# A change to a kernel

A Trainium2 kernel in raw Bass for eight cores. Each change is traced through the code before it is run; then its result is given, and at the end why.

## The inputs

From the reference program:

~~~python
D_MODEL = 1024
BATCH = 8
SEQ = 2048
DEPTH = 1
DEC_BATCH = 128
DEC_SEQ = 4
PLE_DIM = 256
D_SG = D_MODEL
SG_HEADS = 4
SG_HEAD_DIM = D_SG // SG_HEADS
CHUNK = 128
D_LRU = D_MODEL
LRU_BLOCKS = 8
LRU_BLOCK_DIM = D_LRU // LRU_BLOCKS
CONV_WIDTH = 4
LRU_C = 8.0
EPS = 1e-6
D_IN = 3 * D_SG + 2 * D_LRU
def setup_inputs(seed: int = 0) -> dict:
    key = jax.random.key(seed)
    ks = jax.random.split(key, 32)
    f32 = jnp.float32
    def nrm(k, shape, scale):
        return jax.random.normal(k, shape, f32) * scale
    a0 = jax.random.uniform(ks[20], (DEPTH, D_LRU), f32, 0.9, 0.999)
    s0 = a0 ** (1.0 / LRU_C)
    lru_lambda = jnp.log(s0) - jnp.log1p(-s0)
    return {
        'x_prompt': nrm(ks[0], (BATCH, SEQ, D_MODEL), 1.0),
        'x_sample': nrm(ks[1], (DEC_BATCH, DEC_SEQ, D_MODEL), 1.0),
        'p_prompt': nrm(ks[2], (DEPTH, BATCH, SEQ, PLE_DIM), 1.0),
        'p_sample': nrm(ks[3], (DEPTH, DEC_BATCH, DEC_SEQ, PLE_DIM), 1.0),
        'state_conv': nrm(ks[4], (DEPTH, DEC_BATCH, CONV_WIDTH - 1, D_LRU), 1.0),
        'state_lru': nrm(ks[5], (DEPTH, DEC_BATCH, D_LRU), 0.5),
        'norm_pre': 1.0 + nrm(ks[6], (DEPTH, D_MODEL), 0.05),
        'w_in': nrm(ks[7], (DEPTH, D_MODEL, D_IN), D_MODEL ** -0.5),
        'sg_norm': 1.0 + nrm(ks[8], (DEPTH, D_SG), 0.05),
        'sg_w': nrm(ks[9], (DEPTH, SG_HEADS, CHUNK, CHUNK), 0.5 * CHUNK ** -0.5),
        'sg_b': 1.0 + nrm(ks[10], (DEPTH, SG_HEADS, CHUNK), 0.05),
        'conv_w': nrm(ks[11], (DEPTH, CONV_WIDTH, D_LRU), CONV_WIDTH ** -0.5),
        'conv_b': nrm(ks[12], (DEPTH, D_LRU), 0.02),
        'lru_wa': nrm(ks[13], (DEPTH, LRU_BLOCKS, LRU_BLOCK_DIM, LRU_BLOCK_DIM), LRU_BLOCK_DIM ** -0.5),
        'lru_ba': nrm(ks[14], (DEPTH, D_LRU), 0.02),
        'lru_wx': nrm(ks[15], (DEPTH, LRU_BLOCKS, LRU_BLOCK_DIM, LRU_BLOCK_DIM), LRU_BLOCK_DIM ** -0.5),
        'lru_bx': nrm(ks[16], (DEPTH, D_LRU), 0.02),
        'lru_lambda': lru_lambda,
        'w_branch_sg': nrm(ks[17], (DEPTH, D_SG, D_MODEL), D_SG ** -0.5),
        'w_branch_lru': nrm(ks[18], (DEPTH, D_LRU, D_MODEL), D_LRU ** -0.5),
        'w_merge': nrm(ks[19], (DEPTH, D_MODEL, 2 * D_MODEL), D_MODEL ** -0.5),
        'b_merge': nrm(ks[21], (DEPTH, 2 * D_MODEL), 0.02),
        'w_out': nrm(ks[22], (DEPTH, D_MODEL, D_MODEL), D_MODEL ** -0.5),
        'norm_post': 1.0 + nrm(ks[23], (DEPTH, D_MODEL), 0.05),
        'w_ple': nrm(ks[24], (DEPTH, PLE_DIM, D_MODEL), PLE_DIM ** -0.5),
        'w_ple_gate': nrm(ks[25], (DEPTH, D_MODEL, D_MODEL), D_MODEL ** -0.5),
        'b_ple_gate': nrm(ks[26], (DEPTH, D_MODEL), 0.02),
    }
~~~

## The kernel

This version passes the check below. Parts that the changes do not touch are left out, as marked.

~~~python
import contextlib
import numpy as np
import concourse.bass as bass
import concourse.mybir as mybir
from concourse.bass_utils import run_bass_kernel_spmd
F32 = mybir.dt.float32
BF16 = mybir.dt.bfloat16
AF = mybir.ActivationFunctionType
ALU = mybir.AluOpType
NCORES = 8
D = 1024
KC = 8
TPR = 2048
NSQ = 16
TSM = 64
NTOK = TPR + TSM
PLE = 256
EPS = 1e-6
NT = 17
# ... lines 20 to 22 left out
LAG = 7
NX = 7
V0, B0, C0, O0 = 0, 8, 40, 72
def rows(t):
    return 128 if t < 16 else 64
# ... lines 28 to 30 left out
def v_step(j):
    out = []
    if 1 <= j <= NT:
        out.append((0, j - 1))
    if 1 + LAG <= j <= NT + LAG:
        out.append((1, j - 1 - LAG))
    return out
NSTEP = NT + LAG + 1
V_NO = {hv: n for n, hv in enumerate(x for j in range(NSTEP) for x in v_step(j))}
def bank_plan():
    banks, before, last = {}, {}, {}
    def take(key, bs):
        banks[key] = bs
        before[key] = [last[b] for b in bs if b in last]
        before[key] = list(dict.fromkeys(before[key]))
# ... lines 46 to 82 left out
def build_nc():
# ... lines 84 to 100 left out
    norm_pre = din("norm_pre", [1, D])
    sg_norm = din("sg_norm", [1, D])
    norm_post = din("norm_post", [1, D])
    yout = dout("yout", [NTOK, D])
# ... lines 105 to 107 left out
    chunkv_o = dout("chunkv", [TSM, D])
    with contextlib.ExitStack() as es:
        def sb(name, shape, dt):
            return es.enter_context(nc.sbuf_tensor(name, list(shape), dt))
        def sem(name):
            return es.enter_context(nc.semaphore(name))
        hT = sb("hT", [128, KC, NTOK], BF16)
        zy = sb("zy", [128, KC, NT * 128], BF16)
        ylru = sb("ylru", [128, KC, NTOK], BF16)
        mg = sb("mg", [128, KC, NTOK], BF16)
        ring = sb("ring", [128, NRING, KC, 128], BF16)
        S = sb("S", [128, 8192], F32)
# ... lines 120 to 124 left out
        ones_b = sb("ones_b", [128, 128], BF16)
# ... lines 126 to 132 left out
        WTs = sb("WTs", [64, 4, 64], BF16)
        bias2 = sb("bias2", [128, 1792], BF16)
        h0T = sb("h0T", [128, 8, 16], F32)
        fin_p = sb("fin_p", [128, KC, 4], F32)
        smalls = sb("smalls", [128, 64], F32)
# ... lines 138 to 144 stand in the diff
        d_r = [sem(f"d_r{i}") for i in range(NRING)]
        d_o = sem("d_o")
        d_wab = sem("d_wab")
        d_pT = sem("d_pT")
        d_wpl = sem("d_wpl")
        d_npost = sem("d_npost")
        d_wg = [sem(f"d_wg{i}") for i in range(2)]
        d_x1T = [sem(f"d_x1T{i}") for i in range(3)]
        d_out = sem("d_out")
        d_y = [sem(f"d_y{i}") for i in range(3)]
# ... lines 155 to 160 left out
        act_nrm = sem("act_nrm")
# ... lines 162 to 172 left out
        dve_msv = sem("dve_msv")
        pool_rsv = sem("pool_rsv")
# ... lines 175 to 228 left out
        pe_G = sem("pe_G")
        pe_P = sem("pe_P")
        act_sso = sem("act_sso")
        act_x1b = sem("act_x1b")
        act_tgt = sem("act_tgt")
        dve_mso = sem("dve_mso")
        pool_rso = sem("pool_rso")
        dve_x1s = sem("dve_x1s")
        dve_x1 = sem("dve_x1")
        dve_gp = sem("dve_gp")
        dve_y = sem("dve_y")
# ... lines 240 to 257 left out
        norms = S[0:1, 4096:6144]
# ... lines 259 to 284 left out
        pT = S[:, 4096:6208].bitcast(BF16).rearrange("p (j t) -> p j t", j=2)
        wpl = S[:, 6208:7232].bitcast(BF16).rearrange("p (j n) -> p j n", j=2)
        npost = smp[:, 0:1024]
        wg = halves(hT, 0, 8192).rearrange("p (s k n) -> p s k n", s=8, k=KC)
# ... lines 289 to 291 left out
        def x1T(t): return halves(zy, 22528 + (t % 3) * 2048, 1024).rearrange("p (k t) -> p k t", k=KC)
        def tgt(t): return words(ylru, (t % 2) * 4096, 1024)
        junk_o = halves(ylru, 20480, 1024)
        def yv(t): return words(ylru, 8192 + (t % 3) * 4096, 1024)
# ... lines 296 to 304 left out
        bghi = bias2[:, 768:1792]
        def q4(ap): return ap.rearrange("p (q t) -> p q t", t=4)
        def q5(ap): return ap.rearrange("p (q t) -> p q t", t=5)
        def c5(ap): return ap.rearrange("p (c q t) -> p c q t", c=8, t=5)
        def c4(ap): return ap.rearrange("p c (q t) -> p c q t", t=4)
        def pair(key):
            b = BANKS[key][0]
# ... lines 312 to 317 stand in the diff
        def so(t): return 48 + 3 * (t % 3)
        def wait_hT(te, t):
            te.wait_ge(dve_hT if t % 2 else act_hT, t // 2 + 1)
        def wait_empty(te, key):
            for old in BEFORE[key]:
                if old == "ris":
                    te.wait_ge(act_ris, 1)
                elif old[0] == "v":
                    te.wait_ge(dve_nv, V_NO[old[1:]] + 1)
                elif old[0] == "T":
# ... lines 328 to 332 left out
        def tensor_engine():
            te = nc.tensor
            mm = te.matmul
            def wait_chunk(i):
                te.wait_ge(d_r[i % NRING], 16 * (i // NRING + 1))
            def transposes(t):
                n = rows(t)
                b = BANKS[("T", t)][0]
                wait_empty(te, ("T", t))
                te.wait_ge(dve_xn, t + 1)
                for k in range(KC):
                    i = te.transpose(bankT(b)[:, k, 0:n], xn(t)[0:n, k * 128:(k + 1) * 128], ident[0:n, 0:n])
                i.then_inc(pe_T, 1)
            def v_half(half, t):
                n = rows(t)
                b = BANKS[("v", half, t)][0]
                if t == 0:
                    for s in range(4):
                        wait_chunk(4 * half + s)
                wait_empty(te, ("v", half, t))
                wait_hT(te, t)
                for k in range(KC):
                    i = mm(psA[0:n, b, :].rearrange("p (s t) -> p s t", s=4), lhsT=hT[:, k, t * 128:t * 128 + n],
                           rhs=ring[:, 4 * half:4 * half + 4, k, :], start=(k == 0), stop=(k == KC - 1))
                i.then_inc(pe_v, 1)
            def proj(key, i, src, done):
# ... lines 359 to 362 left out
                for h in range(2):
                    c0 = l0(u) + h * 512
                    for k in range(KC):
                        m = mm(psA[:, BANKS[key][h], :], lhsT=ring[:, i % NRING, k, :], rhs=src[:, k, c0:c0 + 512],
# ... lines 367 to 369 left out
            def proj_s(b, j, i, src):
                for k in range(KC):
                    m = mm(psA[:, b, j * 64:(j + 1) * 64], lhsT=ring[:, i % NRING, k, :], rhs=src[:, k, TPR:NTOK],
                           start=(k == 0), stop=(k == KC - 1))
                return m
            def spatial(u):
                c, head = u // 2, u // 4
                wait_empty(te, ("s", u))
                for h in range(2):
                    b = BANKS[("s", u)][h]
                    mm(psA[:, b, :].rearrange("p (j t) -> p j t", j=4), lhsT=ones_b[:],
                       rhs=bhi[:, head:head + 1, :].broadcast_to([128, 4, 128]), start=True, stop=False, skip_group_check=True)
                    for j in range(4):
                        t = (l0(u) + h * 512) // 128 + j
                        i = mm(psA[:, b, j * 128:(j + 1) * 128], lhsT=zy[:, c, t * 128:(t + 1) * 128], rhs=WT[:, head, :],
                               start=False, stop=True, skip_group_check=True)
                i.then_inc(pe_s, 1)
            def gates_ri(u):
                c = u // 2
                te.wait_ge(dve_xcb, u + 1)
                for key, w, done in ((("r", u), 0, pe_r), (("i", u), 1, pe_i)):
                    wait_empty(te, key)
                    for h in range(2):
                        i = mm(psA[:, BANKS[key][h], :], lhsT=wab[:, w, c, :], rhs=xcb(u)[:, h * 512:(h + 1) * 512], start=True, stop=True)
                    i.then_inc(done, 1)
            def samples(c):
# ... lines 396 to 398 left out
                for j, kind in enumerate(("xl", "gl", "u", "g")):
                    proj_s(b, j, chunk(kind, c), hT)
                mm(psA[:, b, 256:320], lhsT=ones_b[:], rhs=bshi[:, head, :], start=True, stop=False)
                mm(psA[:, b, 256:320], lhsT=zy[0:64, c, 2048:2176], rhs=WTs[:, head, :], start=False, stop=True).then_inc(pe_sm, 1)
            def warm_up(n):
                for i in range(n):
                    mm(psA[:, 1, :].rearrange("p (j t) -> p j t", j=4), lhsT=ident[:], rhs=ident[:, None, :].broadcast_to([128, 4, 128]),
# ... lines 406 to 431 stand in the diff
            for c in range(KC):
                a, b = 2 * c, 2 * c + 1
                proj(("xl", a), chunk("xl", c), hT, pe_xl)
                proj(("xl", b), chunk("xl", c), hT, pe_xl)
                proj(("u", a), chunk("u", c), hT, None)
                if c == 0:
                    te.wait_ge(dve_nv, 2 * NT)
# ... lines 439 to 462 left out
            for c in range(KC):
# ... lines 464 to 474 left out
                if c == 0:
                    wait_empty(te, "ris")
                    te.wait_ge(dve_xcbs, 1)
                    for w in range(2):
                        for cc in range(KC):
                            i = mm(psA[:, BANKS["ris"][w], cc * 64:(cc + 1) * 64], lhsT=wab[:, w, cc, :], rhs=xcb_s[:, cc * 64:(cc + 1) * 64],
# ... lines 481 to 490 left out
            def out_proj(t):
                n = rows(t)
                if t < 2:
                    wait_empty(te, ("O", t))
                else:
                    te.wait_ge(dve_x1s, t - 1)
# ... lines 497 to 503 left out
                for hf in range(2):
                    for k in range(KC):
                        i = mm(psA[0:n, pair_o(t) + hf, :].rearrange("p (s t) -> p s t", s=4), lhsT=mg[:, k, t * 128:t * 128 + n],
                               rhs=ring[:, o0 + 4 * hf:o0 + 4 * hf + 4, k, :], start=(k == 0), stop=(k == KC - 1))
                i.then_inc(pe_o, 1)
            def gate(t):
# ... lines 510 to 527 stand in the diff
                for hf in range(2):
                    if t == 0 and hf == 0:
# ... lines 530 to 539 stand in the diff
            out_proj(2)
            ple(0)
            out_proj(3)
            for t in range(NT - 1):
                gate(t)
                if t:
                    ple(t)
                if t + 4 < NT:
                    out_proj(t + 4)
            ple(NT - 1)
            gate(NT - 1)
# ... lines 551 to 558 stand in the diff
                n = rows(t)
                act(out=junk_x(t)[0:n, :], in_=xt(t)[0:n, :], func=AF.Square,
                    accum_out=smalls[0:n, sx(t):sx(t) + 1])._wait_ge(d_x[t % NX], 16 * (t // NX + 1)).then_inc(act_ssx, 1)
            def copy_hT(t):
                n = rows(t)
                b = BANKS[("T", t)][0]
                act(out=hT[:, :, t * 128:t * 128 + n], in_=bankT(b)[:, :, 0:n], func=AF.Copy)._wait_ge(pe_T, t + 1).then_inc(act_hT, 1)
            def square_v(half, t):
                n = rows(t)
                no = V_NO[(half, t)]
                b = BANKS[("v", half, t)][0]
                se.wait_ge(pe_v, no + 1)
                for hh in range(2):
                    act(out=junk_v(no)[0:n, hh * 256:(hh + 1) * 256], in_=psA[0:n, b, hh * 256:(hh + 1) * 256], func=AF.Square,
                        accum_out=smalls[0:n, sv(no) + hh:sv(no) + hh + 1]).then_inc(act_ssv, 1)
            def setup():
                se.wait_ge(d_pv, 16)
                act(out=cct[:, 0:8], in_=pv[:, 56:64], func=AF.Exp, scale=-1.0).then_inc(act_cct, 1)
                act(out=cct[:, 8:16], in_=cct[:, 0:8], func=AF.Ln, bias=1.0)._wait_ge(act_cct, 1).then_inc(act_cct, 1)
            act(out=junk_x(3)[:, 0:2], in_=nhalf[:], func=AF.Square)._wait_ge(dve_const, 1)
            square_x(0)
            act(out=npre, in_=psA[:, 2:4, :].rearrange("p a b -> p (a b)"), func=AF.Copy)._wait_ge(pe_nrm, 1).then_inc(act_nrm, 1)
            act(out=nsg, in_=psA[:, 4:6, :].rearrange("p a b -> p (a b)"), func=AF.Copy)._wait_ge(pe_nrm, 2).then_inc(act_nrm, 1)
            square_x(1)
# ... lines 583 to 596 stand in the diff
                c = u // 2
                if u >= 2:
                    se.wait_ge(dve_ysg, u - 1)
                act(out=xlb(u)[:, 3:1027], in_=pair(("xl", u)), func=AF.Copy)._wait_ge(pe_xl, u + 1)
                i = act(out=xc(u), in_=pair(("xl", u)), func=AF.Identity, scale=CW(3, c), bias=CB(c))
# ... lines 602 to 604 left out
            def copy_s(u):
                if u % 2 == 0:
                    se.wait_ge(dve_halo, u // 2 + 1)
                se.wait_ge(dve_conv, 3 * u + 3)
                act(out=xlb(u)[:, 3:1027], in_=pair(("s", u)), func=AF.Copy)._wait_ge(pe_s, u + 1).then_inc(act_s, 1)
            def exp_a(u):
                c = u // 2
                act(out=ab(u), in_=ab(u), func=AF.Exp, scale=SA(c), bias=SA(c))._wait_ge(act_r, u + 1).then_inc(act_a, 1)
            def square_a(u):
                if u >= 2:
                    se.wait_ge(dve_ylru, u - 1)
                act(out=wb(u), in_=ab(u), func=AF.Square)._wait_ge(act_a, u + 1).then_inc(act_sq, 1)
            def mult(u):
                act(out=wb(u), in_=wb(u), func=AF.Sqrt, scale=-0.25, bias=0.25)._wait_ge(act_sq, u + 1).then_inc(act_mult, 1)
            def silu_gl(u):
                if u >= 3:
                    se.wait_ge(dve_ylru, u - 2)
                act(out=p_(u), in_=pair(("gl", u)), func=AF.Silu)._wait_ge(pe_gl, u + 1).then_inc(act_gl, 1)
            def tanh_ri(u):
                c = u // 2
                if u >= 3:
                    se.wait_ge(dve_scan, u - 2)
                act(out=ab(u), in_=pair(("r", u)), func=AF.Tanh, scale=0.5, bias=HBA(c))._wait_ge(pe_r, u + 1).then_inc(act_r, 1)
                act(out=bt(u), in_=pair(("i", u)), func=AF.Tanh, scale=0.5, bias=HBX(c))._wait_ge(pe_i, u + 1).then_inc(act_i, 1)
            def silu_g(u):
                if u:
                    se.wait_ge(dve_ysg, u)
                act(out=sgv, in_=pair(("g", u)), func=AF.Silu)._wait_ge(pe_g, u + 1).then_inc(act_g, 1)
            def samples(c):
                b = BANKS[("sm", c)][0]
                ps = psA[:, b, 0:320].rearrange("p (j t) -> p j t", j=5)
                if c:
                    se.wait_ge(dve_ysgs, c)
# ... lines 638 to 640 left out
            se.wait_ge(dve_set, 7)
# ... lines 642 to 669 left out
            def tanh_m(v):
                c = v // 2
                if v >= 2:
                    se.wait_ge(dve_mg, v - 1)
                elif v == 1:
                    se.wait_ge(dve_scan, NU - 1)
                act(out=ta(v), in_=pair(("ma", v)), func=AF.Tanh, scale=0.5, bias=HBMA(c))._wait_ge(pe_ma, v + 1).then_inc(act_ma, 1)
                act(out=tb(v), in_=pair(("mb", v)), func=AF.Tanh, scale=0.5, bias=HBMB(c))._wait_ge(pe_mb, v + 1).then_inc(act_mb, 1)
            def sample_gates(c):
                b = BANKS[("smg", c)][0]
                if c == 0:
                    se.wait_ge(dve_ylru, NU)
                if c >= 2:
                    se.wait_ge(dve_mgs, c - 1)
                act(out=tsg[:, c % 2, 0, :], in_=psA[:, b, 0:64], func=AF.Tanh, scale=0.5, bias=HBMA(c))._wait_ge(pe_smg, c + 1)
                act(out=tsg[:, c % 2, 1, :], in_=psA[:, b, 64:128], func=AF.Tanh, scale=0.5, bias=HBMB(c)).then_inc(act_smg, 1)
            def sample_recurrence():
                b = BANKS["ris"][0]
                se.wait_ge(pe_ris, 1)
                se.wait_ge(dve_a5, 1)
                for c in range(KC):
                    act(out=tr_s[:, c, :], in_=psA[:, b, c * 64:(c + 1) * 64], func=AF.Tanh, scale=0.5, bias=HBA(c))
                    i = act(out=ti_s[:, c, :], in_=psA[:, b + 1, c * 64:(c + 1) * 64], func=AF.Tanh, scale=0.5, bias=HBX(c))
                i.then_inc(act_ris, 1)
                se.wait_ge(act_ris, 1)
                for c in range(KC):
                    i = act(out=c5(a5)[:, c, :, 1:5], in_=q4(tr_s[:, c, :]), func=AF.Exp, scale=SA(c), bias=SA(c))
                i.then_inc(act_ws, 1)
                act(out=q4(w_s), in_=q5(a5)[:, :, 1:5], func=AF.Square)._wait_ge(act_ws, 1).then_inc(act_ws, 1)
                act(out=w_s, in_=w_s, func=AF.Sqrt, scale=-0.25, bias=0.25)._wait_ge(act_ws, 2).then_inc(act_ws, 1)
# ... lines 700 to 705 left out
            def square_o(t):
                n = rows(t)
                se.wait_ge(pe_o, t + 1)
                if t:
                    se.wait_ge(act_sso, t)
                o2 = psA[0:n, pair_o(t):pair_o(t) + 2, :].rearrange("p a b -> p (a b)")
                act(out=junk_o[0:n, :], in_=o2, func=AF.Square, accum_out=smalls[0:n, so(t):so(t) + 1]).then_inc(act_sso, 1)
            def cast_x1(t):
                n = rows(t)
                if t >= 3:
                    se.wait_ge(d_x1T[t % 3], 16 * (t // 3))
                act(out=x1b(t)[0:n, :], in_=x1(t)[0:n, :], func=AF.Copy)._wait_ge(dve_x1, t + 1).then_inc(act_x1b, 1)
            def tanh_g(t):
# ... lines 719 to 725 stand in the diff
            cast_x1(0)
            cast_x1(1)
            for t in range(NT - 1):
                if t + 2 < NT:
                    square_o(t + 2)
# ... lines 731 to 739 stand in the diff
            tsc = ve.tensor_scalar
            tt = ve.tensor_tensor
            copy = ve.tensor_copy
            ve.memset(nhalf[:], -0.5)
            ve.memset(one_f[:], 1.0)
            ve.memset(ones_b[:], 1.0).then_inc(dve_const, 1)
            ve.memset(bias2[:], 0.0).then_inc(dve_zero, 1)
            def ms_x(t):
                n = rows(t)
                c0 = sx(t)
                tsc(out=smalls[0:n, c0 + 1:c0 + 2], in0=smalls[0:n, c0:c0 + 1], scalar1=1.0 / D, scalar2=EPS, op0=ALU.mult,
                    op1=ALU.add)._wait_ge(act_ssx, t + 1).then_inc(dve_msx, 1)
            def norm_x(t):
                n = rows(t)
                if t == 0:
                    ve.wait_ge(act_nrm, 1)
                if t >= 3:
                    ve.wait_ge(pe_T, t - 2)
                stt(out=xn(t)[0:n, :], in0=xt(t)[0:n, :], scalar=smalls[0:n, sx(t) + 2:sx(t) + 3], in1=npre[0:n, :], op0=ALU.mult,
                    op1=ALU.mult)._wait_ge(pool_rsx, t + 1).then_inc(dve_xn, 1)
            def copy_hT(t):
                n = rows(t)
                b = BANKS[("T", t)][0]
                copy(out=hT[:, :, t * 128:t * 128 + n], in_=bankT(b)[:, :, 0:n])._wait_ge(pe_T, t + 1).then_inc(dve_hT, 1)
            def ms_v(half, t):
                n = rows(t)
                no = V_NO[(half, t)]
                c0 = sv(no)
                tsc(out=smalls[0:n, c0 + 2:c0 + 4], in0=smalls[0:n, c0:c0 + 2], scalar1=1.0 / 256, scalar2=EPS, op0=ALU.mult,
                    op1=ALU.add)._wait_ge(act_ssv, 2 * no + 2).then_inc(dve_msv, 1)
            def norm_v(half, t):
                n = rows(t)
                no = V_NO[(half, t)]
                b = BANKS[("v", half, t)][0]
                if no == 0:
                    ve.wait_ge(act_nrm, 2)
                ve.wait_ge(pool_rsv, no + 1)
                for hh in range(2):
                    ch = half * 4 + hh * 2
                    if t < 16:
                        dst = zy[0:n, ch:ch + 2, t * 128:(t + 1) * 128]
                    else:
                        dst = zf[0:n, ch * 128:(ch + 2) * 128].rearrange("p (c t) -> p c t", c=2)
                    i = stt(out=dst, in0=psA[0:n, b, hh * 256:(hh + 1) * 256].rearrange("p (c t) -> p c t", c=2),
                            scalar=smalls[0:n, sv(no) + 4 + hh:sv(no) + 5 + hh],
                            in1=nsg[0:n, ch * 128:(ch + 2) * 128].rearrange("p (c t) -> p c t", c=2), op0=ALU.mult, op1=ALU.mult)
                i.then_inc(dve_nv, 1)
                if t == 16:
                    copy(out=zy[0:n, half * 4:half * 4 + 4, 2048:2176],
                         in_=zf[0:n, half * 512:(half + 1) * 512].rearrange("p (c t) -> p c t", c=4))._wait_ge(dve_nv, no + 1).then_inc(dve_zs, 1)
            def setup_rows():
                ve.wait_ge(d_rows, 16)
                ve.wait_ge(pool_mask, 3)
                ve.wait_ge(dve_zero, 1)
                copy(out=bias2[0:2, :], in_=rows_f[0:2, :]).then_inc(dve_set, 1)
                copy(out=rows_t[0:2, :], in_=bias2[0:2, :])._wait_ge(dve_set, 1).then_inc(dve_set, 1)
                stt(out=bias2[0:2, :], in0=rows_t[0:2, :], scalar=negm[:, 0:1], in1=rows_f[0:2, :], op0=ALU.mult, op1=ALU.add)._wait_ge(dve_set, 2).then_inc(dve_set, 1)
                ve.memset(xlb(0)[:, 0:3], 0.0)._wait_ge(dve_set, 3).then_inc(dve_set, 1)
            def setup():
                ve.wait_ge(d_small, 16 * 4)
                ve.wait_ge(pool_mask, 5)
                copy(out=WT[:], in_=sgw_f).then_inc(dve_set, 1)
                copy(out=WTs[:], in_=sgws_f[0:64]).then_inc(dve_set, 1)
                copy(out=xls7[:, :, :, 0:3], in_=sconvT.rearrange("p (c q j) -> p c q j", c=8, j=3))
                ve.wait_ge(act_cct, 2)
# ... lines 805 to 829 stand in the diff
                c = u // 2
                for j in range(3):
                    if u % 2 and j == 1:
                        times_u(u - 1)
                    i = stt(out=xc(u), in0=xlb(u)[:, j:j + 1024], scalar=CW(j, c), in1=xc(u), op0=ALU.mult, op1=ALU.add)
# ... lines 835 to 839 left out
                if u >= 2:
                    ve.wait_ge(pe_i, u - 1)
                copy(out=xcb(u), in_=xc(u))._wait_ge(dve_conv, 3 * u + 3).then_inc(dve_xcb, 1)
            def halo(u):
# ... lines 844 to 846 left out
                ve.wait_ge(dve_halo, c + 1)
            def times_u(u):
                tt(out=xlb(u)[:, 3:1027], in0=xlb(u)[:, 3:1027], in1=pair(("u", u)), op=ALU.mult)._wait_ge(act_s, u + 1).then_inc(dve_us, 1)
            def recur(u):
                c = u // 2
                ve.wait_ge(act_mult, u + 1)
                tt(out=bt(u), in0=wb(u), in1=bt(u), op=ALU.mult)._wait_ge(dve_ix, u + 1).then_inc(dve_bt, 1)
                init = 0.0 if u % 2 == 0 else wb(u - 1)[:, 1023:1024]
                ve.tensor_tensor_scan(out=wb(u), data0=ab(u), data1=bt(u), initial=init, op0=ALU.mult,
                                      op1=ALU.add)._wait_ge(dve_bt, u + 1).then_inc(dve_scan, 1)
                if u == 4:
                    ve.wait_ge(d_out, 16)
                tt(out=ylru[:, c, l0(u):l0(u) + 1024], in0=wb(u), in1=p_(u), op=ALU.mult)._wait_ge(dve_scan, u + 1).then_inc(dve_ylru, 1)
                if u % 2:
                    copy(out=fin_p[:, c, 3:4], in_=wb(u)[:, 1023:1024]).then_inc(dve_fin, 1)
            def gate_x(u):
                stt(out=bt(u), in0=bt(u), scalar=1.0, in1=xc(u), op0=ALU.add, op1=ALU.mult)._wait_ge(act_i, u + 1).then_inc(dve_ix, 1)
            def gated(u):
                c = u // 2
                ve.wait_ge(dve_us, u + 1)
                tt(out=zy[:, c, l0(u):l0(u) + 1024], in0=xlb(u)[:, 3:1027], in1=sgv, op=ALU.mult)._wait_ge(act_g, u + 1).then_inc(dve_ysg, 1)
            def samples(c):
                b = BANKS[("sm", c)][0]
                ps = psA[:, b, 0:320].rearrange("p (j t) -> p j t", j=5)
                tt(out=us_s[:], in0=sg_s[:], in1=ps[:, 2, :], op=ALU.mult)._wait_ge(act_sm, c + 1).then_inc(dve_sms, 1)
                tt(out=zy[:, c, TPR:NTOK], in0=us_s[:], in1=ps[:, 4, :], op=ALU.mult)._wait_ge(dve_sms, c + 1).then_inc(dve_ysgs, 1)
# ... lines 873 to 888 left out
            ve.memset(a5, 0.0).then_inc(dve_a5, 1)
            for c in range(KC):
                tsc(out=q4(xc_s[:, c, :]), in0=xls7[:, c, :, 3:7], scalar1=CW(3, c), scalar2=CB(c), op0=ALU.mult, op1=ALU.add).then_inc(dve_convs, 1)
            for j in range(3):
                ve.wait_ge(dve_convs, 8 * (j + 1))
                for c in range(KC):
                    stt(out=q4(xc_s[:, c, :]), in0=xls7[:, c, :, j:j + 4], scalar=CW(j, c), in1=q4(xc_s[:, c, :]), op0=ALU.mult,
                        op1=ALU.add).then_inc(dve_convs, 1)
# ... lines 897 to 899 left out
            def branch_a(v):
                ve.wait_ge(act_ma, v + 1)
                stt(out=ta(v), in0=ta(v), scalar=1.0, in1=pair(("bA", v)), op0=ALU.add, op1=ALU.mult)._wait_ge(pe_bA, v + 1).then_inc(dve_t1, 1)
            def branch_b(v):
                c = v // 2
                if v == 4:
                    ve.wait_ge(d_out, 64)
                stt(out=tb(v), in0=tb(v), scalar=1.0, in1=pair(("bB", v)), op0=ALU.add, op1=ALU.mult)._wait_ge(pe_bB, v + 1).then_inc(dve_t2, 1)
                tt(out=mg[:, c, l0(v):l0(v) + 1024], in0=ta(v), in1=tb(v), op=ALU.add)._wait_ge(dve_t2, v + 1).then_inc(dve_mg, 1)
            def sample_recurrence():
                ve.wait_ge(act_ris, 1)
                flat = xc_s.rearrange("p c t -> p (c t)")
                ti = ti_s.rearrange("p c t -> p (c t)")
                stt(out=ti, in0=ti, scalar=1.0, in1=flat, op0=ALU.add, op1=ALU.mult).then_inc(dve_rs, 1)
                copy(out=q5(bt5)[:, :, 0], in_=h0T[:].rearrange("p c q -> p (c q)"))
                ve.wait_ge(act_ws, 3)
                tt(out=q5(bt5)[:, :, 1:5], in0=q4(w_s), in1=q4(ti), op=ALU.mult)._wait_ge(dve_rs, 1).then_inc(dve_rs, 1)
                ve.tensor_tensor_scan(out=h5, data0=a5, data1=bt5, initial=0.0, op0=ALU.mult, op1=ALU.add)._wait_ge(dve_rs, 2).then_inc(dve_rs, 1)
                tt(out=c4(ylru[:, :, TPR:NTOK]), in0=c5(h5)[:, :, :, 1:5], in1=c4(p_s), op=ALU.mult)._wait_ge(dve_rs, 3).then_inc(dve_ylrus, 1)
            def sample_merge(c):
                b = BANKS[("smb", c)][0]
                t2 = tsg[:, c % 2]
                ve.wait_ge(act_smg, c + 1)
                stt(out=t2, in0=t2, scalar=1.0, in1=psA[:, b, 0:128].rearrange("p (j t) -> p j t", j=2), op0=ALU.add,
                    op1=ALU.mult)._wait_ge(pe_smb, c + 1).then_inc(dve_smb, 1)
                tt(out=mg[:, c, TPR:NTOK], in0=tsg[:, c % 2, 0, :], in1=tsg[:, c % 2, 1, :], op=ALU.add)._wait_ge(dve_smb, c + 1).then_inc(dve_mgs, 1)
# ... lines 926 to 937 left out
            def ms_o(t):
                n = rows(t)
                c0 = so(t)
                tsc(out=smalls[0:n, c0 + 1:c0 + 2], in0=smalls[0:n, c0:c0 + 1], scalar1=1.0 / D, scalar2=4.0 * EPS, op0=ALU.mult,
                    op1=ALU.add)._wait_ge(act_sso, t + 1).then_inc(dve_mso, 1)
            def out_norm(t):
                n = rows(t)
                if t == 0:
                    ve.wait_ge(d_npost, 16)
                o2 = psA[0:n, pair_o(t):pair_o(t) + 2, :].rearrange("p a b -> p (a b)")
                stt(out=x1(t)[0:n, :], in0=o2, scalar=smalls[0:n, so(t) + 2:so(t) + 3], in1=npost[0:n, :], op0=ALU.mult,
# ... lines 949 to 965 stand in the diff
            out_norm(1)
            for t in range(NT):
                if t + 2 < NT:
                    ms_o(t + 2)
                if t:
                    out_gate(t - 1, 1)
                if t + 2 < NT:
# ... lines 973 to 978 stand in the diff
                o = i - NRING
                if o >= 0:
                    if o < B0:
                        ge.wait_ge(pe_v, V_NO[(o // 4, NT - 1)] + 1)
                    elif o < C0:
# ... lines 984 to 995 left out
            def rstd(done, no, before, c_in, c_out, w, n):
                ge.wait_ge(before, no)
                ge.tensor_tensor(out=smalls[0:n, c_out:c_out + w], in0=smalls[0:n, c_in:c_in + w], in1=nhalf[0:n, 0:w], op=ALU.pow).then_inc(done, 1)
# ... lines 999 to 1015 left out
            for i in range(4):
                refill(i)
            ge.wait_ge(dve_const, 1)
            ge.affine_select(out=ones_b[:], in_=ones_b[:], compare_op=ALU.is_ge, fill=0.0, base=1, pattern=[[0, 128]],
# ... lines 1020 to 1040 stand in the diff
                    ge.dma_start(out=wab[:].rearrange("p a b c -> p (a b c)"), in_=wab_in).then_inc(d_wab, 16)
                if 11 <= j < 15:
                    refill(j - 3)
            for i in range(12, C0 + 12):
                refill(i)
            ge.wait_ge(dve_ylru, NU)
            ge.dma_start(out=pT.rearrange("p j t -> p (j t)"), in_=pin).then_inc(d_pT, 16)
            ge.dma_start(out=wpl.rearrange("p j n -> p (j n)"), in_=wpl_in).then_inc(d_wpl, 16)
# ... lines 1049 to 1051 left out
            for hf in range(2):
                ge.dma_start(out=wg[:, 4 * hf:4 * hf + 4].rearrange("p s k n -> p (s k n)"),
                             in_=wpg[:, hf * 4096:(hf + 1) * 4096]).then_inc(d_wg[hf], 16)
            for t in range(NT):
                rstd(pool_rso, t + 1, dve_mso, so(t) + 1, so(t) + 2, 1, rows(t))
        def sync_engine():
            sp = nc.sync
            def load_x(t):
                if t >= NX:
                    sp.wait_ge(dve_xn, t - NX + 1)
                sp.dma_start(out=xt(t)[0:rows(t), :], in_=xin[t * 128:t * 128 + rows(t), :]).then_inc(d_x[t % NX], 16)
            load_x(0)
            sp.wait_ge(d_x[0], 16)
            load_x(1)
            for t in range(2, 5):
                sp.wait_ge(d_r[t - 1], 16)
                load_x(t)
            for t in range(5, NT):
                load_x(t)
                if t == 10:
                    sp.dma_start(out=sgw_f, in_=sgw.rearrange("p (h t) -> p h t", h=4)).then_inc(d_small, 16)
                    sp.dma_start(out=sgws_f[0:64], in_=sgws.rearrange("p (h t) -> p h t", h=4)).then_inc(d_small, 16)
                    sp.dma_start(out=sconvT, in_=sconv).then_inc(d_small, 16)
                    sp.dma_start(out=h0T[:].rearrange("p c q -> p (c q)"), in_=slru).then_inc(d_small, 16)
            sp.wait_ge(dve_nv, 2 * NT)
            sp.dma_start(out=chunkv_o, in_=zf[0:64, :]).then_inc(d_out, 16)
            sp.wait_ge(dve_fin, 16)
            sp.dma_start(out=finp_o, in_=fin_p[:].rearrange("p c j -> p (c j)")).then_inc(d_out, 16)
            sp.wait_ge(dve_ylrus, 1)
            sp.dma_start(out=xls_o, in_=xls7.rearrange("p c q j -> p (c q j)")).then_inc(d_out, 16)
            sp.dma_start(out=hs_o, in_=h5).then_inc(d_out, 16)
            sp.wait_ge(d_out, 64)
            sp.dma_start(out=npost, in_=norm_post.broadcast_to([128, D])).then_inc(d_npost, 16)
            def load_xo(t):
                if t >= 4:
                    sp.wait_ge(dve_x1, t - 3)
                sp.dma_start(out=xo(t)[0:rows(t), :], in_=xin[t * 128:t * 128 + rows(t), :]).then_inc(d_xo[t % 4], 16)
            def transpose_x1(t):
                n = rows(t)
                sp.wait_ge(act_x1b, t + 1)
                if t >= 3:
                    sp.wait_ge(pe_G, t - 2)
                sp.dma_start(out=x1T(t)[:, :, 0:n], in_=x1b(t)[0:n, :], transpose=True).then_inc(d_x1T[t % 3], 16)
            sp.wait_ge(pe_smg, KC)
            for t in range(4):
                load_xo(t)
            transpose_x1(0)
            transpose_x1(1)
            for t in range(NT):
                if t + 4 < NT:
# ... lines 1102 to 1111 stand in the diff
        gpsimd_engine()
        sync_engine()
    return nc
def kernel(x_prompt, x_sample, p_prompt, p_sample, state_conv, state_lru,
           norm_pre, w_in, sg_norm, sg_w, sg_b, conv_w, conv_b,
# ... lines 1117 to 1136 left out
    shared = {
# ... lines 1138 to 1145 left out
        "norm_pre": f(norm_pre).reshape(1, D), "sg_norm": f(sg_norm).reshape(1, D), "norm_post": f(norm_post).reshape(1, D),
    }
    in_maps = []
    for i in range(NCORES):
        sq = slice(NSQ * i, NSQ * (i + 1))
        m = dict(shared)
        m["xin"] = np.concatenate([x_prompt[i], x_sample[sq].reshape(TSM, D)], axis=0)
        p = np.concatenate([p_prompt[0, i], p_sample[0, sq].reshape(TSM, PLE)], axis=0)
# ... lines 1154 to 1172 left out
~~~

## The check

Each version is built for the chip and then run in the instruction-level simulator with its race detector on. The run must end, and the outputs must be finite and agree with the reference within bounds. A version can fail by a data race, a semaphore race, a deadlock, NaN or inf, wrong values, a read of memory that it has not written, or a refusal by the build. The simulator fills memory that was never written with NaN and refuses most reads of bytes that still belong to an earlier tile.

## Change 1, to the kernel above

~~~diff
--- before.py
+++ after.py
@@ -138,7 +138,8 @@
         psA = es.enter_context(nc.psum_tensor("psA", [128, 8, 512], F32))
         d_pv = sem("d_pv")
         d_rows = sem("d_rows")
-        d_nrm = sem("d_nrm")
+        d_npre = sem("d_npre")
+        d_nsg = sem("d_nsg")
         d_small = sem("d_small")
         d_x = [sem(f"d_x{i}") for i in range(NX)]
         d_xo = [sem(f"d_xo{i}") for i in range(4)]
@@ -312,6 +313,8 @@
             return psA[:, b:b + 2, :].rearrange("p a b -> p (a b)")
         def bankT(b): return psA[:, b, :].bitcast(BF16).rearrange("p (k t) -> p k t", k=KC)
         def pair_o(t): return 2 * ((t + 1) % 2)
+        def bank_g(t): return 0 if t == 15 else 4
+        def bank_p(t): return 2 if t == 16 else 6
         def l0(u): return (u % 2) * 1024
         def sx(t): return 3 * (t % 4)
         def sv(n): return 12 + 6 * (n % 6)
@@ -406,26 +409,24 @@
                        start=True, stop=True)
             def broadcast_norms():
                 te.wait_ge(dve_const, 1)
-                te.wait_ge(d_nrm, 32)
                 for q in range(4):
+                    if q % 2 == 0:
+                        te.wait_ge(d_nsg if q else d_npre, 16)
                     i = mm(psA[:, 2 + q, :], lhsT=one_f[:], rhs=norms[:, q * 512:(q + 1) * 512], start=True, stop=True)
                     if q % 2:
                         i.then_inc(pe_nrm, 1)
             te.wait_ge(pool_id, 1)
-            warm_up(3)
             broadcast_norms()
-            for j in range(NSTEP):
-                for half, t in v_step(j):
-                    if half == 0:
-                        v_half(half, t)
+            transposes(0)
+            warm_up(10)
+            te.wait_ge(act_nrm, 2)
+            v_half(0, 0)
+            transposes(1)
+            for j in range(2, NSTEP):
                 if j < NT:
                     transposes(j)
-                if j == 0:
-                    warm_up(16)
-                    te.wait_ge(act_nrm, 2)
                 for half, t in v_step(j):
-                    if half == 1:
-                        v_half(half, t)
+                    v_half(half, t)
             te.wait_ge(dve_set, 7)
             te.wait_ge(pool_ones, 1)
             te.wait_ge(d_wab, 16)
@@ -510,18 +511,22 @@
                 n = rows(t)
                 if t == 0:
                     wait_empty(te, ("G", 0))
+                elif t < 15:
+                    te.wait_ge(act_tgt, t)
+                elif t == 15:
+                    te.wait_ge(dve_x1s, 16)
                 else:
-                    te.wait_ge(act_tgt, t)
+                    te.wait_ge(act_tgt, 16)
                 te.wait_ge(d_x1T[t % 3], 16 * (t // 3 + 1))
-                for hf in range(2):
+                for b, c0, w in ((4, 0, 512), (5, 512, 256), (0, 768, 256)) if t == NT - 1 else ((bank_g(t), 0, 512), (bank_g(t) + 1, 512, 512)):
                     if t == 0:
-                        te.wait_ge(d_wg[hf], 16)
-                    cs = slice(hf * 512, (hf + 1) * 512)
-                    mm(psA[0:n, 4 + hf, :], lhsT=ones_b[:, 0:n], rhs=bghi[:, cs], start=True, stop=False, skip_group_check=True)
+                        te.wait_ge(d_wg[c0 // 512], 16)
+                    s0 = c0 // 128
+                    mm(psA[0:n, b, 0:w], lhsT=ones_b[:, 0:n], rhs=bghi[:, c0:c0 + w], start=True, stop=False, skip_group_check=True)
                     for k in range(KC):
-                        i = mm(psA[0:n, 4 + hf, :].rearrange("p (s t) -> p s t", s=4), lhsT=x1T(t)[:, k, 0:n], rhs=wg[:, 4 * hf:4 * hf + 4, k, :],
+                        i = mm(psA[0:n, b, 0:w].rearrange("p (s t) -> p s t", t=128), lhsT=x1T(t)[:, k, 0:n], rhs=wg[:, s0:s0 + w // 128, k, :],
                                start=False, stop=(k == KC - 1), skip_group_check=True)
-                    if hf or t == NT - 1:
+                    if c0 or t == NT - 1:
                         i.then_inc(pe_G, 1)
             def ple(t):
                 n = rows(t)
@@ -530,10 +535,12 @@
                         wait_empty(te, ("P", 0))
                         te.wait_ge(d_pT, 16)
                         te.wait_ge(d_wpl, 16)
+                    elif t == NT - 1:
+                        te.wait_ge(dve_x1s, NT)
                     elif t:
                         te.wait_ge(dve_gp, 2 * t - 1 + hf)
                     for j in range(2):
-                        i = mm(psA[0:n, 6 + hf, :], lhsT=pT[:, j, t * 128:t * 128 + n], rhs=wpl[:, j, hf * 512:(hf + 1) * 512], start=(j == 0), stop=(j == 1))
+                        i = mm(psA[0:n, bank_p(t) + hf, :], lhsT=pT[:, j, t * 128:t * 128 + n], rhs=wpl[:, j, hf * 512:(hf + 1) * 512], start=(j == 0), stop=(j == 1))
                     i.then_inc(pe_P, 1)
             out_proj(0)
             out_proj(1)
@@ -551,8 +558,8 @@
         def scalar_engine():
             se = nc.scalar
             act = se.activation
-            se.dma_start(out=norms[:, 0:1024], in_=norm_pre).then_inc(d_nrm, 16)
-            se.dma_start(out=norms[:, 1024:2048], in_=sg_norm).then_inc(d_nrm, 16)
+            se.dma_start(out=norms[:, 0:1024], in_=norm_pre).then_inc(d_npre, 16)
+            se.dma_start(out=norms[:, 1024:2048], in_=sg_norm).then_inc(d_nsg, 16)
             se.dma_start(out=rows_f[0:2, :], in_=rows2).then_inc(d_rows, 16)
             se.dma_start(out=pv[:], in_=vecs).then_inc(d_pv, 16)
             def square_x(t):
@@ -583,14 +590,10 @@
             for j in range(NSTEP):
                 if j < NT and j % 2 == 0:
                     copy_hT(j)
-                for half, t in v_step(j):
-                    if half == 0:
-                        square_v(half, t)
                 if j + 2 < NT:
                     square_x(j + 2)
                 for half, t in v_step(j):
-                    if half == 1:
-                        square_v(half, t)
+                    square_v(half, t)
                 if j == 9:
                     setup()
             def evac_xl(u):
@@ -719,7 +722,7 @@
                 n = rows(t)
                 if t >= 2:
                     se.wait_ge(dve_y, 2 * (t - 1))
-                g2 = psA[0:n, 4:6, :].rearrange("p a b -> p (a b)")
+                g2 = psA[0:n, bank_g(t):bank_g(t) + 2, :].rearrange("p a b -> p (a b)")
                 act(out=tgt(t)[0:n, :], in_=g2, func=AF.Tanh, scale=0.5)._wait_ge(pe_G, t + 1).then_inc(act_tgt, 1)
             square_o(0)
             square_o(1)
@@ -731,9 +734,9 @@
                 tanh_g(t)
                 if t + 2 < NT:
                     cast_x1(t + 2)
-            for hf in range(2):
-                cs = slice(hf * 512, (hf + 1) * 512)
-                act(out=tgt(16)[0:64, cs], in_=psA[0:64, 4 + hf, :], func=AF.Tanh, scale=0.5)._wait_ge(pe_G, NT + hf).then_inc(act_tgt, 1)
+            se.wait_ge(dve_y, 2 * (NT - 2))
+            for n, (b, c0, w) in enumerate(((4, 0, 512), (5, 512, 256), (0, 768, 256))):
+                act(out=tgt(16)[0:64, c0:c0 + w], in_=psA[0:64, b, 0:w], func=AF.Tanh, scale=0.5)._wait_ge(pe_G, NT + n).then_inc(act_tgt, 1)
         def vector_engine():
             ve = nc.vector
             stt = ve.scalar_tensor_tensor
@@ -805,25 +808,25 @@
                 tsc(out=cct[:, 16:24], in0=cct[:, 8:16], scalar1=-4.0, scalar2=None, op0=ALU.mult)
                 tsc(out=hb[:, 0:16], in0=pv[:, 40:56], scalar1=0.5, scalar2=None, op0=ALU.mult)
                 tsc(out=hb[:, 16:32], in0=pv[:, 64:80], scalar1=0.5, scalar2=None, op0=ALU.mult).then_inc(dve_set, 1)
-            setup_rows()
+            def of_step(j, half, do):
+                for h, t in v_step(j):
+                    if h == half:
+                        do(h, t)
             ms_x(0)
             norm_x(0)
+            setup_rows()
             ms_x(1)
-            for j in range(NSTEP + 1):
+            for j in range(NSTEP + 2):
+                if j < NT and j % 2:
+                    copy_hT(j)
+                of_step(j - 1, 1, ms_v)
                 if j + 1 < NT:
                     norm_x(j + 1)
-                if j < NT and j % 2:
-                    copy_hT(j)
-                for half, t in v_step(j):
-                    if half == 0:
-                        ms_v(half, t)
                 if j + 2 < NT:
                     ms_x(j + 2)
-                for half, t in v_step(j):
-                    if half == 1:
-                        ms_v(half, t)
-                for half, t in v_step(j - 1):
-                    norm_v(half, t)
+                of_step(j - 1, 0, norm_v)
+                of_step(j, 0, ms_v)
+                of_step(j - 1, 1, norm_v)
                 if j == 11:
                     setup()
             def conv(u):
@@ -949,17 +952,19 @@
                     op1=ALU.mult)._wait_ge(pool_rso, t + 1).then_inc(dve_x1s, 1)
                 ve.wait_ge(d_xo[t % 4], 16 * (t // 4 + 1))
                 tt(out=x1(t)[0:n, :], in0=x1(t)[0:n, :], in1=xo(t)[0:n, :], op=ALU.add)._wait_ge(dve_x1s, t + 1).then_inc(dve_x1, 1)
-            def out_gate(t, hf):
-                n = rows(t)
-                cs = slice(hf * 512, (hf + 1) * 512)
-                if hf == 0 or t == NT - 1:
-                    ve.wait_ge(act_tgt, t + hf + 1 if t == NT - 1 else t + 1)
-                stt(out=tgt(t)[0:n, cs], in0=tgt(t)[0:n, cs], scalar=1.0, in1=psA[0:n, 6 + hf, :], op0=ALU.add,
-                    op1=ALU.mult)._wait_ge(pe_P, 2 * t + hf + 1).then_inc(dve_gp, 1)
-                if t >= 3 and hf == 0:
+            def out_gate(t, part):
+                n = rows(t)
+                c0, w = ((0, 512), (512, 256), (768, 256))[part] if t == NT - 1 else (part * 512, 512)
+                cs = slice(c0, c0 + w)
+                hf = c0 // 512
+                if part == 0 or t == NT - 1:
+                    ve.wait_ge(act_tgt, t + part + 1 if t == NT - 1 else t + 1)
+                stt(out=tgt(t)[0:n, cs], in0=tgt(t)[0:n, cs], scalar=1.0, in1=psA[0:n, bank_p(t) + hf, c0 - hf * 512:c0 - hf * 512 + w],
+                    op0=ALU.add, op1=ALU.mult)._wait_ge(pe_P, 2 * t + hf + 1).then_inc(dve_gp, 1)
+                if t >= 3 and part == 0:
                     ve.wait_ge(d_y[t % 3], 16 * (t // 3))
                 stt(out=yv(t)[0:n, cs], in0=tgt(t)[0:n, cs], scalar=0.5, in1=x1(t)[0:n, cs], op0=ALU.mult,
-                    op1=ALU.add)._wait_ge(dve_gp, 2 * t + hf + 1).then_inc(dve_y, 1)
+                    op1=ALU.add)._wait_ge(dve_gp, 2 * t + part + 1).then_inc(dve_y, 1)
             ms_o(0)
             out_norm(0)
             ms_o(1)
@@ -973,6 +978,7 @@
                     out_norm(t + 2)
                 out_gate(t, 0)
             out_gate(NT - 1, 1)
+            out_gate(NT - 1, 2)
         def gpsimd_engine():
             ge = nc.gpsimd
             def refill(i):
@@ -1020,21 +1026,19 @@
                              channel_multiplier=-1).then_inc(pool_ones, 1)
             rstd(pool_rsx, 1, dve_msx, sx(0) + 1, sx(0) + 2, 1, rows(0))
             rstd(pool_rsx, 2, dve_msx, sx(1) + 1, sx(1) + 2, 1, rows(1))
-            for j in range(NSTEP):
+            def rstd_v(j, half):
+                for h, t in v_step(j):
+                    if h == half:
+                        no = V_NO[(h, t)]
+                        rstd(pool_rsv, no + 1, dve_msv, sv(no) + 2, sv(no) + 4, 2, rows(t))
+            for j in range(NSTEP + 1):
                 if j < 4:
                     refill(4 + j)
-                for half, t in v_step(j):
-                    if half == 0:
-                        no = V_NO[(half, t)]
-                        rstd(pool_rsv, no + 1, dve_msv, sv(no) + 2, sv(no) + 4, 2, rows(t))
+                rstd_v(j - 1, 1)
                 if j + 2 < NT:
                     t = j + 2
                     rstd(pool_rsx, t + 1, dve_msx, sx(t) + 1, sx(t) + 2, 1, rows(t))
-                for half, t in v_step(j):
-                    if half == 0:
-                        continue
-                    no = V_NO[(half, t)]
-                    rstd(pool_rsv, no + 1, dve_msv, sv(no) + 2, sv(no) + 4, 2, rows(t))
+                rstd_v(j, 0)
                 if j == 9:
                     masks()
                 if j == 10:
@@ -1102,10 +1106,14 @@
                     load_xo(t + 4)
                 if t + 2 < NT:
                     transpose_x1(t + 2)
-                sp.wait_ge(dve_y, 2 * t + 2)
-                sp.dma_start(out=yout[t * 128:t * 128 + rows(t), :], in_=yv(t)[0:rows(t), :]).then_inc(d_y[t % 3], 16)
+                if t < NT - 1:
+                    sp.wait_ge(dve_y, 2 * t + 2)
+                    sp.dma_start(out=yout[t * 128:t * 128 + rows(t), :], in_=yv(t)[0:rows(t), :]).then_inc(d_y[t % 3], 16)
+            for n, (c0, w) in enumerate(((0, 512), (512, 256), (768, 256))):
+                sp.wait_ge(dve_y, 2 * NT - 1 + n)
+                sp.dma_start(out=yout[TPR:NTOK, c0:c0 + w], in_=yv(NT - 1)[0:TSM, c0:c0 + w]).then_inc(d_y[(NT - 1) % 3], 16)
             for s in range(3):
-                sp.wait_ge(d_y[s], 16 * len(range(s, NT, 3)))
+                sp.wait_ge(d_y[s], 16 * (len(range(s, NT, 3)) + (2 if s == (NT - 1) % 3 else 0)))
         tensor_engine()
         scalar_engine()
         vector_engine()
~~~

### Trace

1. Hunks in order:
- `d_nrm` becomes `d_npre` and `d_nsg`.
- `bank_g`, `bank_p` are new: gate 15 moves to PSUM banks 0-1, ple 16 to banks 2-3.
- TensorE prologue: `warm_up(3)` goes, 16 becomes 10, and `transposes(j)` now precedes both v halves.
- `gate`: new waits; tile 16 is cut into 512+256+256 columns in banks 4, 5, 0.
- `ple(16)`: waits on `dve_x1s`.
- ScalarE: DMA semaphores; `square_x` ahead of both `square_v`; `tanh_g` bank; three tanh parts for tile 16.
- VectorE: `setup_rows` after `norm_x(0)`; v order changed; `out_gate` in parts.
- GpSimd: half 1 rstd one step later.
- Sync: tile 16 stored in three pieces, final `d_y` count raised.

2. Norm loads. Each DMA adds 16 to its own semaphore. `te.wait_ge(d_nsg if q else d_npre, 16)` runs at q=0 (npre) and q=2 (nsg), and q=1, 3 read the other half of the same row. ScalarE takes banks 2-3 at `pe_nrm` 1 and banks 4-5 at 2. One-transfer semaphores remove any partial-count ambiguity, since the Trainium skill (DMA page) says only the full 16 means that all data landed.

3. Do warm-up or T(0) hit each other? `warm_up` writes bank 1 after `transposes(0)`, in the same position as the removed `warm_up(16)`. The plan lines giving T's banks are left out. The order T(0), warm-up, `act_nrm` 2, v(0,0), T(1) equals the old order through j=0 and j=1, since `v_step(1)` is only (0,0). Old and new write sequences there are identical except for the count of warm-ups.

4. TensorE for j≥2: `transposes(j)`, v(0,j-1), v(1,j-8). `V_NO` numbers half 0 then half 1 inside a step, so `pe_v` still counts in that order. T(j) now comes before v(0,j-1). Could T(j) wait for something issued after it? It waits on `dve_xn` j+1, from VectorE step j-1, and on the plan's earlier bank owner. That plan is unseen; a T owner is an earlier tile, and it would take a v owner to cycle. With v waiting for `act_nrm` 2 (banks 2-5) and T(0) not waiting for it, nothing printed suggests that sharing.

5. VectorE, GpSimd and ScalarE steps, middle trip j=10. VectorE: even, so no copy; `ms_v`(9,1); `norm_x(11)`; `ms_x(12)`; `norm_v`(9,0); `ms_v`(10,0); `norm_v`(9,1). GpSimd: rstd (9,1), x12, (10,0). ScalarE: `copy_hT(10)`, `square_x(12)`, squares (10,0), (10,1).
`ms_v`(9,1) needs ScalarE step 9. `norm_x(11)` needs GpSimd step 9, whose inputs are `ms_v`(8,1) and `ms_x(11)` of VectorE step 9. `norm_v`(9,0) needs GpSimd step 9's last rstd. `ms_v`(10,0) needs TensorE step 10: T(10) needs `norm_x(10)` from VectorE step 9, and v(0,9) needs `dve_hT`, from `copy_hT(9)` at VectorE step 9. `norm_v`(9,1) needs GpSimd's first rstd of step 10. Every edge points backward.

6. First and last trips. At j=1 VectorE begins with `copy_hT(1)`: it needs T(1), after v(0,0), which needs hT(0) from ScalarE step 0 and xn(1) from `norm_x(1)` at VectorE step 0. Both are earlier. At the end NSTEP=25 and the last v is at step 24. VectorE runs j to 26, and j=25 covers `ms_v`(24,1), `norm_v`(24,1). GpSimd runs j to 25 and gives rstd (24,1). `v_step(25)` and `v_step(-1)` are empty. Counts end at 34.

7. Do the thresholds stay monotone? `ms_v` order is (j-1,1), (j,0): consecutive numbers. GpSimd is the same, and `norm_v` is (j-1,0), (j-1,1). So `act_ssv` 2*no+2, `dve_msv` no+1 and `pool_rsv` no+1 each name the intended increment.

8. Statistic slots. `square_x(j+2)` reuses columns of tile j-2. For odd j the `square_v` that used to stand in front is gone. ScalarE's step j-1 `copy_hT(j-1)` waited on `pe_T` j, hence on `norm_x(j-1)`, which follows tile j-2's `ms_x` and `norm_x`. Even j has `copy_hT(j)`. Slots `sv` repeat after six numbers, three steps in the steady state; `norm_v` of no-6 ends at step j-2 on VectorE, and the ordering through the bank wait rests on the left-out plan. `xn` is still guarded by `pe_T` t-2.

9. `setup_rows` after `norm_x(0)`. It waits on `pool_mask` 3. In the old program it preceded `ms_x(0)`, and GpSimd's first rstd waits on `dve_msx` 1, so those masks must come before that rstd; a later position cannot lock. Its writes are `bias2`, `rows_t` and `xlb(0)[:, 0:3]`. Whether `rows_t` overlaps `xn(0)` depends on left-out definitions; no printed line shows it. `dve_set` still counts 4 then 7.

10. gate(15) into banks 0-1. `pair_o(15)` is 0 and out_proj(16) uses 2-3, so tile 15 is the last there. `te.wait_ge(dve_x1s, 16)` means `out_norm(15)` has read them; it waited on `pool_rso` 16, on `ms_o(15)`, on `act_sso` 16, so the square is done too. VectorE does `out_norm(15)` at t=13, which needs nothing from gate 15. `tanh_g(15)` reads `bank_g(15)` = 0-1.

11. ple(16) into banks 2-3: `dve_x1s` 17 is `out_norm(16)`, run at VectorE t=14 before `out_gate(14,0)`. ScalarE's `square_o(16)` comes before `tanh_g(14)`. No cycle with ple(15), which waits on `dve_gp` 29 and 30, both from tile 14.

12. gate(16): `act_tgt` 16 means `tanh_g(15)` has left bank 0 and `tanh_g(14)` banks 4-5. Slices: c0=512 uses `wg[:, 4:6]`, c0=768 `wg[:, 6:8]`; output w=256 gives [s=2, t=128], matching rhs. Each bias matmul has start=True in its own bank; per the Trainium skill (PSUM page) that clears only that bank's bits, so the parts cannot disturb each other's sums. `pe_G` for t<16 rises once, at c0=512, then 17, 18, 19.

13. ScalarE parts wait on `pe_G` 17, 18, 19, reading 4, 5, 0 while TensorE writes a different bank. Before that, `dve_y` 30 frees `tgt(14)`'s slot. `out_gate(16, part)` waits on `act_tgt` 17, 18, 19 and `pe_P` 33, 34, 34; PSUM columns are 2:0-512, 3:0-256, 3:256-512. `dve_gp` and `dve_y` reach 33, 34, 35, equal to 2*16+part+1 and 2*NT-1+n.

14. Stores. `d_y[1]` serves tiles 1, 4, 7, 10, 13, 16: the VectorE wait of 80 precedes the three pieces, and the end value is 16*(6+2)=128, waited in full. Pieces are disjoint columns, rows 2048-2112.

15. Weighing: no fault closes on printed lines. The riskiest new access is gate(15) over out_proj(15)'s banks, closed by `te.wait_ge(dve_x1s, 16)`. Residual doubt sits in the hidden bank plan and the `rows_t` alias. The forecast is a pass.

Verdict before the run: it passes the check (chance of passing: 84 in 100).

### Result

The version passed the check. It also gave the right result on a Trainium2 chip.

## Why change 1 passed

A near version failed with a data race:

~~~text
RaceCondition: Single-core race (core 0)
WRITE(ylru) without proper synchronization with prior op READ(ylru) which is DVE instruction #574, but this WRITE is only synchronized with DVE instructions through #573.
Prior Instruction I-5826 : DVE TensorScalarPtr wait:S[dve_gp]>=30 out=[dt.float32@ylru_set+4608:[[8448, 128], [1, 512]]] in=[dt.float32@ylru_set+512:[[8448, 128], [1, 512]], 0.5, dt.float32@zy_set+2560:[[8704, 128], [1, 512]]] op0=AluOpType.mult reverse0=False op1=AluOpType.add reverse1=False apply_transpose=False is_tensor_scalar_addr=False is_scalar_tensor_tensor=True is_tensor_tensor_scan=False negate_second_output=False  update:S[dve_y]++1
[cut]
~~~

From that version to this one:

~~~diff
--- before.py
+++ after.py
@@ -735,4 +735,5 @@
                 if t + 2 < NT:
                     cast_x1(t + 2)
+            se.wait_ge(dve_y, 2 * (NT - 2))
             for n, (b, c0, w) in enumerate(((4, 0, 512), (5, 512, 256), (0, 768, 256))):
                 act(out=tgt(16)[0:64, c0:c0 + w], in_=psA[0:64, b, 0:w], func=AF.Tanh, scale=0.5)._wait_ge(pe_G, NT + n).then_inc(act_tgt, 1)
~~~

The version holds because the line `se.wait_ge(dve_y, 2 * (NT - 2))`, value 30, stands before the three tanh writes of `tgt(16)`. `tgt(t)` alternates on `t % 2`, so tile 16 reuses tile 14's buffer. The last reader of that buffer is the second instruction of `out_gate(14, 1)`, which raises `dve_y` to 30.

The near version lacks only this line. Its message names that reader: the wait `dve_gp>=30` fits tile 14, part 1, and the input at `ylru_set+512` is the buffer's second half. The shown text does not name the write. It must be the second or third tanh piece, since only those two of the writes behind the added line cover columns 512-1023.

The remaining path is `ple(15)`, which waits on `dve_gp` 30, then gate(16) on the same engine, then `pe_G`. It reaches only the multiply before the reader, which matches "only synchronized with DVE instructions through #573".

In the earlier kernel `ple(16)` waited on `dve_gp` 31 and 32, raised by later VectorE instructions (a strict FIFO queue, by the Trainium skill's TensorE page). The change replaced that wait with `dve_x1s`, which `out_norm(16)` raises before `out_gate(14, 0)` and `out_gate(14, 1)` run, so it says nothing about the last read of the slot and the explicit wait took over. The rule comes from the code and the message.

The trace in hindsight. The forecast was right. Step 13 closed the access that decided the case, with "`dve_y` 30 frees `tgt(14)`'s slot". Steps 10 and 11 checked the banks of gate(15) and `ple(16)`, but step 11 did not list the `dve_gp` 31 and 32 wait that the change removed. Step 15 ranked gate(15)'s banks as riskiest; the near run shows the `tgt(16)` slot as the place that did break. Steps 3, 4, 8 and 9 rested partly on left-out lines: the bank plan and the definition of `rows_t`. The passing run settles those doubts for the simulator, and the chip run gave the right result.

To carry over. When a wait moves to another semaphore because a PSUM bank moved, list every buffer that the old wait also protected through engine order, here the alternating `tgt` slot. Then find the line that now orders the slot's next write after its last read.
